# A change to a kernel

A Trainium2 kernel in raw Bass for eight cores. Each change is traced through the code before it is run; then its result is given, and at the end why.

## The reference

~~~python
import jax, jax.numpy as jnp
from jax import lax
import numpy as np
D_MODEL = 1024
BATCH = 8
SEQ = 2048
DEPTH = 1
D_MIX = D_MODEL
RET_WIDTH = D_MIX // 2
POOL_WIDTH = D_MIX - RET_WIDTH
RET_HEADS = 4
RET_HEAD_DIM = RET_WIDTH // RET_HEADS
RET_CHUNK = 128
ROPE_BASE = 10000.0
POOL_WINDOWS = (2, 4, 8, 16)
POOL_GROUPS = len(POOL_WINDOWS)
POOL_GROUP_DIM = POOL_WIDTH // POOL_GROUPS
IN_COLS = 4 * RET_WIDTH + POOL_WIDTH
N_GROUPS = 4
EXPERTS_PER_GROUP = 8
N_EXPERTS = N_GROUPS * EXPERTS_PER_GROUP
TOP_K_INNER = 2
D_EXPERT = 256
ALPHA = (2.0 * DEPTH) ** 0.25
BETA = (8.0 * DEPTH) ** -0.25
LN_EPS = 1e-5
kernel_name = "hymba_retention_pool_hiermoe_deepnorm_adaln"
def _layer_norm(x, w=None, b=None):
    xf = x.astype(jnp.float32)
    mu = jnp.mean(xf, axis=-1, keepdims=True)
    var = jnp.mean(jnp.square(xf - mu), axis=-1, keepdims=True)
    y = (xf - mu) * lax.rsqrt(var + LN_EPS)
    if w is not None:
        y = y * w.astype(jnp.float32) + b.astype(jnp.float32)
    return y.astype(x.dtype)
def _rotary(t, cos, sin):
    t1, t2 = jnp.split(t, 2, axis=-1)
    return jnp.concatenate([t1 * cos - t2 * sin, t1 * sin + t2 * cos], axis=-1)
def _retention(q, k, v):
    B, S, H, Dh = q.shape
    nc = S // RET_CHUNK
    lg = jnp.log1p(-jnp.exp2(-5.0 - jnp.arange(H, dtype=jnp.float32)))
    qc = q.reshape(B, nc, RET_CHUNK, H, Dh)
    kc = k.reshape(B, nc, RET_CHUNK, H, Dh)
    vc = v.reshape(B, nc, RET_CHUNK, H, Dh)
    i = jnp.arange(RET_CHUNK, dtype=jnp.float32)
    rel = i[:, None] - i[None, :]
    dmat = jnp.where(rel[None] >= 0, jnp.exp(jnp.maximum(rel, 0.0)[None] * lg[:, None, None]), 0.0)
    scores = jnp.einsum('bnchd,bnmhd->bnhcm', qc, kc) * dmat[None, None]
    intra = jnp.einsum('bnhcm,bnmhd->bnchd', scores, vc)
    k_decay = jnp.exp((RET_CHUNK - 1.0 - i)[None, :] * lg[:, None])
    kv = jnp.einsum('bnmhd,hm,bnmhe->nbhde', kc, k_decay, vc)
    chunk_decay = jnp.exp(RET_CHUNK * lg)[None, :, None, None]
    def step(state, kv_n):
        return state * chunk_decay + kv_n, state
    _, prev = lax.scan(step, jnp.zeros((B, H, Dh, Dh), jnp.float32), kv)
    q_decay = jnp.exp((i + 1.0)[:, None] * lg[None, :])
    cross = jnp.einsum('bnchd,nbhde,ch->bnche', qc, prev, q_decay)
    return (intra + cross).reshape(B, S, H, Dh)
def _multi_scale_pool(p):
    B, S, _ = p.shape
    pf = p.astype(jnp.float32)
    cs = jnp.concatenate([jnp.zeros((B, 1, POOL_WIDTH), jnp.float32), jnp.cumsum(pf, axis=1)], axis=1)
    t = jnp.arange(S)
    outs = []
    for g, w in enumerate(POOL_WINDOWS):
        lo_c, hi_c = g * POOL_GROUP_DIM, (g + 1) * POOL_GROUP_DIM
        csg = cs[:, :, lo_c:hi_c]
        upper = csg[:, 1:]
        lower = jnp.pad(csg[:, :S - w + 1], ((0, 0), (w - 1, 0), (0, 0)))
        count = jnp.minimum(t + 1, w).astype(jnp.float32)[None, :, None]
        outs.append((upper - lower) / count - pf[:, :, lo_c:hi_c])
    return jnp.stack(outs, axis=2)
def _hier_moe(u, w_group, b_group, w_router, b_router, w1, w3, w2):
    T = u.shape[0]
    gp = jax.nn.softmax((u @ w_group + b_group).astype(jnp.float32), axis=-1)
    g_prob, g_idx = lax.top_k(gp, 1)
    el = (u @ w_router + b_router).astype(jnp.float32).reshape(T, N_GROUPS, EXPERTS_PER_GROUP)
    sel = jnp.take_along_axis(el, g_idx[:, :, None], axis=1)[:, 0]
    top_v, top_i = lax.top_k(sel, TOP_K_INNER)
    cw = g_prob * jax.nn.softmax(top_v, axis=-1)
    within = jnp.einsum('tk,tke->te', cw, jax.nn.one_hot(top_i, EXPERTS_PER_GROUP, dtype=jnp.float32))
    gates = (jax.nn.one_hot(g_idx[:, 0], N_GROUPS, dtype=jnp.float32)[:, :, None] * within[:, None, :]).astype(u.dtype)
    y = jnp.zeros_like(u)
    for grp in range(N_GROUPS):
        h = jax.nn.silu(jnp.einsum('td,edf->tef', u, w1[grp])) * jnp.einsum('td,edf->tef', u, w3[grp])
        h = h * gates[:, grp, :, None]
        y = y + jnp.einsum('tef,efd->td', h, w2[grp])
    return y
def setup_inputs(seed: int = 0) -> dict:
    key = jax.random.key(seed)
    ks = jax.random.split(key, 24)
    D = D_MODEL
    nrm = jax.random.normal
    col_gain = jnp.concatenate([
        jnp.ones((2 * RET_WIDTH,), jnp.float32),
        jnp.full((RET_WIDTH,), BETA, jnp.float32),
        jnp.ones((RET_WIDTH,), jnp.float32),
        jnp.full((POOL_WIDTH,), BETA, jnp.float32),
    ])
    return {
        "x": nrm(ks[0], (BATCH, SEQ, D), jnp.float32),
        "c": nrm(ks[1], (BATCH, D), jnp.float32),
        "positions": jnp.broadcast_to(jnp.arange(SEQ, dtype=jnp.int32), (BATCH, SEQ)),
        "w_ada": nrm(ks[2], (DEPTH, D, 6 * D), jnp.float32) * D ** -0.5,
        "b_ada": 0.02 * nrm(ks[3], (DEPTH, 6 * D), jnp.float32),
        "w_in": nrm(ks[4], (DEPTH, D, IN_COLS), jnp.float32) * D ** -0.5 * col_gain,
        "ret_gn_w": 1.0 + 0.02 * nrm(ks[5], (DEPTH, RET_WIDTH), jnp.float32),
        "w_pool": nrm(ks[6], (DEPTH, POOL_GROUPS, POOL_GROUP_DIM, POOL_GROUP_DIM), jnp.float32) * POOL_GROUP_DIM ** -0.5,
        "pool_scale": 1.0 + 0.02 * nrm(ks[7], (DEPTH, POOL_WIDTH), jnp.float32),
        "w_out": nrm(ks[8], (DEPTH, D_MIX, D), jnp.float32) * D_MIX ** -0.5 * BETA,
        "ln1_w": 1.0 + 0.02 * nrm(ks[9], (DEPTH, D), jnp.float32),
        "ln1_b": 0.02 * nrm(ks[10], (DEPTH, D), jnp.float32),
        "w_group": nrm(ks[11], (DEPTH, D, N_GROUPS), jnp.float32) * D ** -0.5,
        "b_group": 0.01 * nrm(ks[12], (DEPTH, N_GROUPS), jnp.float32),
        "w_router": nrm(ks[13], (DEPTH, D, N_EXPERTS), jnp.float32) * D ** -0.5,
        "b_router": 0.01 * nrm(ks[14], (DEPTH, N_EXPERTS), jnp.float32),
        "w1": nrm(ks[15], (DEPTH, N_GROUPS, EXPERTS_PER_GROUP, D, D_EXPERT), jnp.float32) * D ** -0.5 * BETA,
        "w3": nrm(ks[16], (DEPTH, N_GROUPS, EXPERTS_PER_GROUP, D, D_EXPERT), jnp.float32) * D ** -0.5 * BETA,
        "w2": nrm(ks[17], (DEPTH, N_GROUPS, EXPERTS_PER_GROUP, D_EXPERT, D), jnp.float32) * D_EXPERT ** -0.5 * BETA,
        "ln2_w": 1.0 + 0.02 * nrm(ks[18], (DEPTH, D), jnp.float32),
        "ln2_b": 0.02 * nrm(ks[19], (DEPTH, D), jnp.float32),
    }
def reference(x, c, positions, w_ada, b_ada, w_in, ret_gn_w, w_pool, pool_scale, w_out,
              ln1_w, ln1_b, w_group, b_group, w_router, b_router, w1, w3, w2, ln2_w, ln2_b):
    B, S, D = x.shape
    inv_freq = ROPE_BASE ** (-jnp.arange(0, RET_HEAD_DIM, 2, dtype=jnp.float32) / RET_HEAD_DIM)
    ang = positions.astype(jnp.float32)[..., None] * inv_freq
    cos, sin = jnp.cos(ang)[:, :, None, :], jnp.sin(ang)[:, :, None, :]
    c_act = jax.nn.silu(c)
    for l in range(DEPTH):
        ada = (c_act @ w_ada[l] + b_ada[l])[:, None, :]
        shift1, scale1, gate1, shift2, scale2, gate2 = jnp.split(ada, 6, axis=-1)
        u = _layer_norm(x) * (1.0 + scale1) + shift1
        proj = u @ w_in[l]
        q, k, v, g, p = jnp.split(proj, [RET_WIDTH, 2 * RET_WIDTH, 3 * RET_WIDTH, 4 * RET_WIDTH], axis=-1)
        hs = (B, S, RET_HEADS, RET_HEAD_DIM)
        qr = _rotary(q.reshape(hs).astype(jnp.float32), cos, sin)
        kr = _rotary(k.reshape(hs).astype(jnp.float32), cos, sin) * RET_HEAD_DIM ** -0.5
        r = _retention(qr, kr, v.reshape(hs).astype(jnp.float32))
        r_mu = jnp.mean(r, axis=-1, keepdims=True)
        r_var = jnp.mean(jnp.square(r - r_mu), axis=-1, keepdims=True)
        r = ((r - r_mu) * lax.rsqrt(r_var + LN_EPS)).reshape(B, S, RET_WIDTH) * ret_gn_w[l]
        ret_out = jax.nn.silu(g) * r.astype(x.dtype)
        pooled = _multi_scale_pool(p).astype(x.dtype)
        pool_out = jnp.einsum('bsgc,gcd->bsgd', pooled, w_pool[l]).reshape(B, S, POOL_WIDTH) * pool_scale[l]
        mix = jnp.concatenate([ret_out, pool_out], axis=-1) @ w_out[l]
        x = _layer_norm(ALPHA * x + gate1 * mix, ln1_w[l], ln1_b[l])
        u2 = _layer_norm(x) * (1.0 + scale2) + shift2
        y = _hier_moe(u2.reshape(B * S, D), w_group[l], b_group[l], w_router[l], b_router[l],
                      w1[l], w3[l], w2[l]).reshape(B, S, D)
        x = _layer_norm(ALPHA * x + gate2 * y, ln2_w[l], ln2_b[l])
    return x
~~~

## The kernel

This version passes the check below. Parts that the changes do not touch are left out, as marked.

~~~python
import numpy as np
from contextlib import ExitStack
import concourse.bass as bass
import concourse.mybir as mybir
from concourse.bass_utils import run_bass_kernel_spmd
F32 = mybir.dt.float32
BF16 = mybir.dt.bfloat16
I32 = mybir.dt.int32
ALU = mybir.AluOpType
AF = mybir.ActivationFunctionType
AX = mybir.AxisListType
T = 2048
D = 1024
NT = 16
H = 4
NE = 32
ALPHA = 2.0 ** 0.25
LN_EPS = 1e-5
POOL_WINDOWS = (2, 4, 8, 16)
BIG = 1.0e9
TWO_PI = float(2.0 * np.pi)
CAP = 256
NOV = 15
NU = NE + NOV
# ... lines 25 to 30 stand in the diff
GRAN = 16
DMA_SEMS = {"sp": 24, "pool": 24}
class Prog:
# ... lines 34 to 39 stand in the diff
        self.regs = {}
    def region(self, name, off, n):
        self.reg[name] = (off, n)
    def _keys(self, name):
        r = self.reg.get(name)
        if r is None:
            return (name,)
        return range(r[0] // GRAN, (r[0] + r[1] + GRAN - 1) // GRAN)
    def _add(self, eng, fns, reads, writes, cost, mb, rank):
        if eng in ("act", "dve"):
            pr = [r for r in reads if r.startswith("pb")]
            reads = [r for r in reads if not r.startswith("pb")]
            writes = list(writes) + pr
        i = len(self.ops)
        preds = set()
        for name in reads:
            for k in self._keys(name):
# ... lines 57 to 59 left out
                s[1].append(i)
        for name in writes:
            for k in self._keys(name):
                s = self.state.setdefault(k, [None, []])
                if s[0] is not None:
                    preds.add(s[0])
                preds.update(s[1])
                self.state[k] = [i, []]
        preds.discard(i)
        self.ops.append([eng, fns, preds, cost, mb, rank])
        return i
# ... lines 71 to 79 stand in the diff
            self.bulk.append(i)
        return i
    def schedule(self):
        n = len(self.ops)
        succ = [[] for _ in range(n)]
        left = [0] * n
        for i, o in enumerate(self.ops):
            left[i] = len(o[2])
            for p in o[2]:
                succ[p].append(i)
        lat = {"pe": 0.45, "act": 0.2, "dve": 0.15, "pool": 0.25, "sp": 0.2}
# ... lines 91 to 93 left out
        for i in range(n):
            if not left[i]:
                ready[self.ops[i][0]].append(i)
# ... lines 97 to 100 left out
        while len(order) < n:
            best = None
            for e in ENGS:
# ... lines 104 to 106 left out
                c = min((self.ops[i][5] + i, i) for i in ready[e] if est[i] <= t0 + 0.02)
# ... lines 108 to 111 left out
            order.append(i)
            eng, _, _, cost, mb, _ = self.ops[i]
            self.starts[i] = (t0, cost)
            t0 = max(t0, est[i])
            if mb is None:
                free[e] = t0 + cost
# ... lines 118 to 136 left out
    def emit(self, nc, stack):
# ... lines 138 to 145 left out
        for i in order:
            eng, fns, preds, _, mb, _ = self.ops[i]
            sn = seen[eng]
            waits = {}
            need = [info[p] for p in preds]
            key = None
            if mb is not None:
                key = ("d", eng, nd[eng] % DMA_SEMS[eng])
# ... lines 154 to 168 left out
            if mb is None:
                cnt[eng] += 1
                info[i] = (eng, cnt[eng], dict(sn), len(info))
                streams[eng].append((list(waits.items()), fns, eng))
            else:
                dval[key] = dval.get(key, 0) + 16
                info[i] = (key, dval[key], dict(sn), len(info))
                streams[eng].append((list(waits.items()), fns, key))
        sems = {}
        for e in ENGS:
            sems[e] = stack.enter_context(nc.semaphore("s_" + e))
        for key in dval:
            sems[key] = stack.enter_context(nc.semaphore("d_%s_%d" % (key[1], key[2])))
# ... lines 182 to 204 left out
def _consts():
# ... lines 206 to 215 left out
    invf = (np.concatenate([inv_freq, inv_freq]) / (2 * np.pi))[:, None]
# ... lines 217 to 220 left out
    amat = np.zeros((128, 3, 4, 128), np.float64)
# ... lines 222 to 231 left out
    rcst = np.zeros((128, 288), np.float64)
    rcst[:, 0:128] = np.arange(128)[None, :]
    for k in range(2):
        for n in range(NT):
            rcst[:, 128 + k * NT + n] = k * T + n * 128 + m + 1.0
    rcst[:, 160:192] = 4096 * np.arange(32)[None, :]
    rcst[:, 192:256] = (32 * (np.arange(64) // 2) + np.arange(64) % 2)[None, :]
    rcst[:, 256:271] = np.arange(15)[None, :]
    rcst[:, 271] = m
    rcst[:, 272:279] = (CAP * np.arange(1, 8))[None, :]
    rcst[:, 279:281] = np.arange(2)[None, :]
# ... lines 243 to 246 left out
    small[:, 8:9] = invf
    f = lambda a: np.ascontiguousarray(a.astype(np.float32))
    return dict(rcst=f(rcst), tri=f(tri), ident=f(np.eye(128)), perm=f(perm), mask=f(mask.reshape(128, 512)),
                small=f(small), amat=f(amat.reshape(128, 1536))), cd
# ... lines 251 to 254 left out
def build_nc():
    consts, CD = _consts()
    nc = bass.Bass("TRN2", target_bir_lowering=False)
    def din(name, shape, dt=F32):
        return nc.dram_tensor(name, list(shape), dt, kind="ExternalInput").ap()
    x = din("x", [T, D])
    cols = din("cols", [128, 64])
    pos = din("pos", [1, T], I32)
    w_ada = din("w_ada", [128, 12 * 4096])
    w_in = din("w_in", [128, 5 * 4096])
    w_pool = din("w_pool", [128, 512])
    w_out = din("w_out", [128, 8192])
    ln1w = din("ln1w", [1, D]); ln1b = din("ln1b", [1, D])
    ln2w = din("ln2w", [1, D]); ln2b = din("ln2b", [1, D])
    wr = din("wr", [128, 288]); br = din("br", [1, 36])
    w123 = din("w123", [NE * 128, 6144])
    c_rt = din("rcst", [128, 288]); c_tri = din("tri", [128, 128])
    c_ident = din("ident", [128, 128]); c_perm = din("perm", [128, 128])
# ... lines 273 to 278 stand in the diff
    X, CAT, WO, S0 = 0, 16384, 24576, 28672
    st = ExitStack()
    with st:
        M = st.enter_context(nc.sbuf_tensor("M", [128, 50632], F32))
        RC = st.enter_context(nc.sbuf_tensor("RC", [128, 1552], F32))
        G2 = st.enter_context(nc.sbuf_tensor("G2", [128, 1024], F32))
        pps = [st.enter_context(nc.psum_tensor("pp%d" % i, [128, 1024], F32)) for i in range(4)]
# ... lines 286 to 291 left out
        def B(names, off, ncol, dt=F32, pat=None, **kw):
            for nm in (names if isinstance(names, (list, tuple)) else [names]):
                P.region(nm, off, ncol)
            v = M[:, off:off + ncol]
            if dt != F32:
                v = v.bitcast(dt)
            if pat:
                v = v.rearrange(pat, **kw)
            return v
# ... lines 301 to 305 left out
        def dve(fn, reads, writes, cost, **kw):
            return P.op("dve", fn, reads, writes, cost, **kw)
        def act(fn, reads, writes, cost, **kw):
            return P.op("act", fn, reads, writes, cost, **kw)
        def pe(fns, reads, writes, cost, **kw):
            return P.op("pe", fns, reads, writes, cost, **kw)
        ident = C(128); identb = C(64, BF16); permb = C(64, BF16)
        colsb = C(64)
        ccol, bcol, psc, gnc = colsb[:, 0:8], colsb[:, 8:56], colsb[:, 56:60], colsb[:, 60:64]
        adaCol = C(48); cbf = C(4, BF16); sm = C(16)
        vdec, epsq, invf = sm[:, 0:4], sm[:, 4:8], sm[:, 8:9]
        wr_sb = C(288).rearrange("p (k n) -> p k n", k=8)
        br_b = C(36); stat = C(256); gst_all = C(160); adaT = C(128); rcst = C(288); negh = C(4)
        wsl = {}
        for j, blk in enumerate(WORDER):
            wsl[blk] = B("win%d" % blk, X + j * 2048, 2048, BF16, "p (k n) -> p k n", k=8)
        uTb = [B(["uT%d_%d" % (i, k) for k in range(0)], X + 10240 + i * 2048, 2048, BF16, "p (k t) -> p k t", k=8) for i in range(2)]
        for i in range(2):
            for k in range(8):
                P.region("uT%d_%d" % (i, k), X + 10240 + i * 2048 + k * 256, 256)
        xn = [B("xn%d" % i, X + 14336 + i * 512, 512, BF16) for i in range(4)]
        ada = [B("ada%d" % i, (CAT + i * 2048) if i < 4 else (WO + (i - 4) * 2048), 2048, BF16, "p (k n) -> p k n", k=8) for i in range(6)]
        cat = []
        for t in range(NT):
            cat.append(B([], CAT + t * 512, 512, BF16, "p (k t) -> p k t", k=8))
            P.region("catlo%d" % t, CAT + t * 512, 256)
            P.region("cathi%d" % t, CAT + t * 512 + 256, 256)
        catall = M[:, CAT:CAT + 8192].bitcast(BF16).rearrange("p (n k t) -> p n k t", n=16, k=8)
        wout = B("wout", WO, 4096, BF16, "p (k d) -> p k d", k=8)
        for k in range(8):
            P.region("wout%d" % k, WO + k * 512, 512)
        s_ = S0
        cs_all = B([], s_, 2048); sn_all = B([], s_ + 2048, 2048)
        for b in range(4):
# ... lines 340 to 345 stand in the diff
        pooled = B([], s_ + 8448, 1024, BF16, "p (n g t) -> p n g t", n=4, g=4)
        for i in range(4):
            P.region("pooled%d" % i, s_ + 8448 + i * 256, 256)
        rt1 = [B("rt1%d" % i, s_ + 9472 + i * 512, 512) for i in range(2)]
        rt2 = [B("rt2%d" % i, s_ + 10496 + i * 512, 512) for i in range(2)]
        qb = [B("qb%d" % i, s_ + 11520 + i * 256, 256, BF16) for i in range(2)]
        qT = [B([], s_ + 12032 + i * 2048, 1024, BF16, "p (h t) -> p h t", h=4) for i in range(2)]
        krT = [B([], s_ + 13056 + i * 2048, 1024, BF16, "p (h t) -> p h t", h=4) for i in range(2)]
        for i in range(2):
            for h in range(4):
                P.region("q%d_%d" % (i, h), s_ + 12032 + i * 2048 + h * 256, 256)
                P.region("k%d_%d" % (i, h), s_ + 13056 + i * 2048 + h * 256, 256)
        NV = 6
        vt = [B("v%d" % i, s_ + 16128 + i * 256, 256, BF16) for i in range(NV)]
        kt = [B("kt%d" % i, s_ + 17664 + i * 256, 256, BF16) for i in range(2)]
        S = B("S", s_ + 18176, 512)
        prev = [B("prev%d" % i, s_ + 18688 + i * 256, 256, BF16) for i in range(2)]
        maskT = B("maskT", s_ + 19200, 512, F32, "p (h c) -> p h c", h=4)
        sT = [B("sT%d" % i, s_ + 19712 + i * 256, 256, BF16, "p (h c) -> p h c", h=4) for i in range(2)]
        sg = [B("sg%d" % i, s_ + 20224 + i * 256, 256, BF16) for i in range(2)]
# ... lines 366 to 408 stand in the diff
        act(lambda e: e.activation(out=cs_all, in_=cs_all, func=AF.Sin, scale=TWO_PI), ["cs%d" % b for b in range(4)], ["cs%d" % b for b in range(4)], 1.9)
        def ada_chunk(j):
            sl = j if j < 4 else 4 + j % 2
            bank = 6 + j % 2
            c0 = j * 4
            fns = []
            for i in range(4):
                for k in range(8):
                    fns.append(lambda e, i=i, k=k: e.matmul(pb(bank)[:, i:i + 1], lhsT=ada[sl][:, k, i * 128:(i + 1) * 128], rhs=cbf[:, k:k + 1],
                                                           start=(k == 0), stop=(k == 7)))
            pe(fns, ["cbf", "ada%d" % sl], ["pb%d" % bank], 3.6)
# ... lines 420 to 422 left out
            if addv:
                dve(lambda e: e.tensor_scalar(out=adaCol[:, c0:c0 + 4], in0=adaCol[:, c0:c0 + 4], scalar1=32.0, scalar2=None, op0=ALU.mult),
                    ["adaCol%d" % j], ["adaCol%d" % j], 0.12)
        def gate_row(j0, dst, key, mul):
# ... lines 427 to 435 left out
            act(lambda e: e.activation(out=dst, in_=pp(3), func=AF.Copy, scale=mul), ["pb6", "pb7"], [key], c_act(1024))
        def ln_tail(col0, key, eps, two=False):
            s1, s2, nm, rs = [stat[:, col0 + i:col0 + i + 1] for i in range(4)]
            dve(lambda e: e.tensor_scalar(out=nm, in0=s1, scalar1=-1.0 / 1024.0, scalar2=None, op0=ALU.mult), [key + "s1"], [key + "nm"], 0.13)
            dve(lambda e: e.scalar_tensor_tensor(out=rs, in0=s1, scalar=nm, in1=s2, op0=ALU.mult, op1=ALU.add), [key + "s1", key + "nm", key + "s2"], [key + "rs"], 0.15)
            dve(lambda e: e.tensor_scalar(out=rs, in0=rs, scalar1=1024.0 * eps, scalar2=None, op0=ALU.add), [key + "rs"], [key + "rs"], 0.13)
            P.op("pool", lambda e: e.tensor_tensor(out=rs, in0=rs, in1=negh[:, 0:1], op=ALU.pow), [key + "rs", "negh"], [key + "rs"], 0.65)
# ... lines 443 to 451 stand in the diff
            act(lambda e: e.activation(out=xn[i], in_=xb, func=AF.Copy, accum_out=stat[:, c0:c0 + 1]), [kx], ["xn%d" % i, key + "s1"], 1.25)
            nm, rs = ln_tail(c0, key, LN_EPS)
            dve(lambda e: e.tensor_scalar(out=xn[i], in0=xb, scalar1=nm, scalar2=rs, op0=ALU.add, op1=ALU.mult), [kx, key + "nm", key + "rs"], ["xn%d" % i], 0.81)
        def a1_block(b):
            u = uTb[b % 2]
            for j in range(4):
                bank = j % 2
# ... lines 459 to 471 left out
        def tok_proj(t, blk):
# ... lines 473 to 476 left out
            pe([lambda e, kc=kc: e.matmul(pb(bank), lhsT=u[:, kc, is_], rhs=wsl[blk][:, kc, :], start=(kc == 0), stop=(kc == 7)) for kc in range(8)],
               ["uT%d_%d" % (b % 2, kc) for kc in range(8)] + ["win%d" % blk], ["pb%d" % bank], 1.8)
            return bank
        def p_tile(t):
# ... lines 481 to 485 left out
            for g in range(4):
                gs = slice(g * 128, (g + 1) * 128)
                rhs = amat0[:, g, :] if t == 0 else amat[:, 0, g, :]
                fns.append(lambda e, gs=gs, rhs=rhs: e.matmul(pb(4)[:, gs], lhsT=pc[:, gs], rhs=rhs, start=True, stop=(t == 0)))
# ... lines 490 to 505 left out
        def rot(b, which, h):
# ... lines 507 to 511 left out
            bs = slice(b * 512, (b + 1) * 512)
# ... lines 513 to 518 left out
            dst = (qT if which == 0 else krT)[b % 2]
# ... lines 520 to 525 left out
        def ret_a(t):
# ... lines 527 to 540 left out
            if t < NT - 1:
# ... lines 542 to 544 left out
                dve(lambda e: e.tensor_tensor(out=kt[t % 2].rearrange("p (h d) -> p h d", h=4), in0=pbb(b0)[:, 0:512].rearrange("p (h d) -> p h d", h=4),
                                              in1=vdec.unsqueeze(2).to_broadcast([128, 4, 128]), op=ALU.mult),
                    ["pb%d" % b0, "sm"], ["kt%d" % (t % 2)], 0.69)
# ... lines 548 to 550 left out
                for h in range(4):
                    dve(lambda e, h=h: e.scalar_tensor_tensor(out=S[:, hsl[h]], in0=S[:, hsl[h]], scalar=CD[h], in1=pb(b2)[:, hsl[h]], op0=ALU.mult, op1=ALU.add),
# ... lines 553 to 556 left out
            for h in range(4):
                fns.append(lambda e, h=h: e.matmul(pb(7)[:, hsl[h]], lhsT=sT[t % 2][:, h, :], rhs=v[:, hsl[h]], start=True, stop=False))
                fns.append(lambda e, h=h: e.matmul(pb(7)[:, hsl[h]], lhsT=qr[:, h, is_], rhs=prev[t % 2][:, hsl[h]], start=False, stop=True))
# ... lines 560 to 568 left out
            dve(lambda e: e.tensor_tensor(out=gr, in0=gm.rearrange("p (h two) -> p h two", two=2)[:, :, 1], in1=epsq, op=ALU.add), gms + ["sm"], [gk + "r"], 0.15)
            P.op("pool", lambda e: e.tensor_tensor(out=gr, in0=gr, in1=negh, op=ALU.pow), [gk + "r", "negh"], [gk + "r"], 1.0)
            for h in range(4):
                dve(lambda e, h=h: e.tensor_scalar(out=rn[:, hsl[h]], in0=pb(7)[:, hsl[h]], scalar1=gm[:, 2 * h:2 * h + 1], scalar2=gr[:, h:h + 1],
                                                   op0=ALU.subtract, op1=ALU.mult), ["pb7", gk + "r"] + gms, ["rn"], 0.29)
            dve(lambda e: e.tensor_tensor(out=ro[t % 2], in0=rn, in1=sg[t % 2], op=ALU.mult), ["rn", "sg%d" % (t % 2)], ["ro%d" % (t % 2)], 0.69)
        def ret_b(t):
            hsl = [slice(h * 128, (h + 1) * 128) for h in range(4)]
            b3 = r_bank()
            pe([lambda e, h=h: e.transpose(out=pbb(b3)[:, hsl[h]], in_=ro[t % 2][:, hsl[h]], identity=identb) for h in range(4)],
# ... lines 579 to 605 stand in the diff
                    a1_tile(t + 4)
                if t % 2 == 1 and t < 16:
                    j = 4 + t // 2
                    ada_chunk(j)
                    if j + 2 < 12:
                        ada_load(j + 2)
                if b > 0:
                    v_tile(t - 4)
                    ret_a(t - 4)
                    if t - 5 >= 0:
                        ret_b(t - 5)
            pool_block(b)
# ... lines 618 to 624 stand in the diff
        sc2_b = B("sc2b", S0 + 8192, 1024); sh2_b = B("sh2b", S0 + 9216, 1024)
        junk = B("junk", S0 + 10240, 512, BF16)
        lgt_all = B([], S0 + 10752, 576, F32, "p (n c) -> p n c", n=16)
        for t in range(NT):
            P.region("lgt%d" % t, S0 + 10752 + t * 36, 36)
        P.region("lgt", S0 + 10752, 576)
        def a5_head():
            P.dma("pool", lambda e: e.dma_start(out=wout.rearrange("p k d -> p (k d)"), in_=w_out), writes=["wout"], mb=4.2)
            gate_row(4, gate_b, "gate_b", 1.0)
            for k in range(8):
                if k < 4:
                    dve(lambda e, k=k: e.scalar_tensor_tensor(out=wout[:, k, :], in0=wout[:, k, :], scalar=gnc[:, k:k + 1], in1=gate_b, op0=ALU.mult, op1=ALU.mult),
# ... lines 637 to 657 stand in the diff
                pe([lambda e, kc=kc, hh=hh: e.matmul(pb(2 * mp + hh), lhsT=cat[t][:, kc, :], rhs=wout[:, kc, hh * 512:(hh + 1) * 512],
                                                     start=(kc == 0), stop=(kc == 7)) for kc in range(8)],
                   ["catlo%d" % t, "cathi%d" % t, "wout"], [mk[hh]], 1.8)
# ... lines 661 to 667 stand in the diff
            dve(lambda e: e.scalar_tensor_tensor(out=at, in0=at, scalar=rs, in1=ln1b_b, op0=ALU.mult, op1=ALU.add, accum_out=stat[:, c2:c2 + 1]),
                ["ln1b", k1 + "rs"], [ka, k2 + "s1"], 1.32)
            act(lambda e: e.activation(out=junk, in_=at, func=AF.Square, accum_out=stat[:, c2 + 1:c2 + 2]), [ka], ["junk", k2 + "s2"], 1.25)
            nm2, rs2 = ln_tail(c2, k2, LN_EPS)
            xq = xn2[i]
            kx = "xn2%d" % i
            dve(lambda e: e.scalar_tensor_tensor(out=xq, in0=at, scalar=nm2, in1=sc2_b, op0=ALU.add, op1=ALU.mult), [ka, "sc2b", k2 + "nm"], [kx], 1.24)
            dve(lambda e: e.scalar_tensor_tensor(out=xq, in0=xq, scalar=rs2, in1=sh2_b, op0=ALU.mult, op1=ALU.add), ["sh2b", k2 + "rs"], [kx], 1.24)
            P.dma("pool", lambda e: e.dma_start(out=u2d[t * 128:(t + 1) * 128, :], in_=xq), reads=[kx], writes=["u2d%d" % t], mb=0.5)
            for hf in range(2):
                pe([lambda e, kc=kc: e.transpose(out=pb(2 + kc // 4)[:, (kc % 4) * 128:(kc % 4 + 1) * 128], in_=xq[:, kc * 128:(kc + 1) * 128], identity=ident)
                    for kc in range(hf * 4, hf * 4 + 4)], [kx, "ident"], ["pb%d" % (2 + hf)], 0.8)
            act(lambda e: e.activation(out=u2f[i].rearrange("p k t -> p (k t)"), in_=pp(1), func=AF.Copy), ["pb2", "pb3"], ["u2f%d" % i], c_act(1024))
            pe([lambda e, kc=kc: e.matmul(pb(4)[:, 0:36], lhsT=u2f[i][:, kc, :], rhs=wr_sb[:, kc, :], start=(kc == 0), stop=(kc == 7)) for kc in range(8)],
               ["u2f%d" % i, "wr"], ["pb4"], 2.6)
            dve(lambda e: e.tensor_tensor(out=lgt_all[:, t, :], in0=pb(4)[:, 0:36], in1=br_b, op=ALU.add), ["pb4", "brb"], ["lgt%d" % t], 0.19)
        wbase = [S0 + 12080, S0 + 15152, CAT, CAT + 3072, CAT + 6144, CAT + 9216, S0 + 18224]
        wflat = [B("w%d" % i, o, 3072, BF16) for i, o in enumerate(wbase)]
# ... lines 686 to 688 left out
        ug = [B("ug%d" % i, S0 + i * 512, 512, BF16) for i in range(2 * NUG)]
        IX = S0 + 4096
        gidx = B([], IX, 96, I32); sidx = B([], IX + 96, 96, I32); gslot = B([], IX + 192, 96); widx = B("widx", IX + 288, 16, I32)
        for nm, off in (("gidx", 0), ("sidx", 96), ("gslot", 192)):
            P.region(nm + "sta", IX + off, 64)
            P.region(nm + "ovr", IX + off + 64, 32)
        uTg = [B([], S0 + 4400 + i * 1024, 1024, BF16, "p (k t) -> p k t", k=8) for i in range(2)]
        for i in range(2):
            for a in range(2):
                P.region("uTg%d%d" % (i, a), S0 + 4400 + i * 1024 + a * 512, 512)
        hT = [B("hT%d" % i, S0 + 6448 + i * 256, 256, BF16, "p (c t) -> p c t", c=2) for i in range(2)]
        s_t = [B("s_t%d" % i, S0 + 6960 + i * 512, 512) for i in range(2)]
        yst = [B("yst%d" % i, S0 + 7984 + i * 1024, 1024) for i in range(4)]
        seq = list(range(11))
        rest = list(range(11, NE))
        ov = list(range(NE, NU))
# ... lines 705 to 720 left out
        def sg_(off, ncol, dt=F32):
            v = M[:, Q + off:Q + off + ncol]
            return v.bitcast(dt) if dt != F32 else v
        def onehot(c0, n, table, ps, first, last, cc):
            i = cc % 2
            cs = slice(c0, c0 + 4)
# ... lines 727 to 798 left out
        def slots_out(n, ps, c0, key, off):
# ... lines 800 to 804 left out
            cs = slice(c0, c0 + n)
# ... lines 806 to 814 left out
        def route_over():
# ... lines 816 to 824 left out
            def dw(fn, rd=(), cost=0.6, wr=("rW",)):
                dve(fn, ["rW"] + list(rd), list(wr), cost)
# ... lines 827 to 830 left out
            dm(lambda e: e.tensor_tensor(out=cmp7, in0=totS.unsqueeze(2).to_broadcast([128, 32, 7]),
                                         in1=thr7.unsqueeze(1).to_broadcast([128, 32, 7]), op=ALU.is_gt), ["rcst"], 0.4)
            dm(lambda e: e.tensor_reduce(out=cpad[0][:, 16:48], in_=cmp7, axis=AX.X, op=ALU.add), (), 0.4)
            dm(lambda e: e.tensor_copy(out=ovn, in_=cpad[0][:, 16:48]))
            for i, s in enumerate((1, 2, 4, 8, 16)):
# ... lines 836 to 838 left out
            dm(lambda e: e.tensor_tensor(out=obase, in0=incl, in1=ovn, op=ALU.subtract))
            bo = lambda ap_: ap_.unsqueeze(1).to_broadcast([128, 15, 32])
            i15 = io15.unsqueeze(2).to_broadcast([128, 15, 32])
            dw(lambda e: e.tensor_tensor(out=ow1, in0=i15, in1=bo(obase), op=ALU.is_ge), ["rcst", "rg"])
            dw(lambda e: e.tensor_tensor(out=ow2, in0=i15, in1=bo(incl), op=ALU.is_lt), ["rcst", "rg"])
            dw(lambda e: e.tensor_tensor(out=ow1, in0=ow1, in1=ow2, op=ALU.mult))
            dw(lambda e: e.tensor_tensor(out=ow2, in0=ow1, in1=bo(obase), op=ALU.mult), ["rg"])
            dw(lambda e: e.tensor_reduce(out=wob[:, 0:15], in_=ow2, axis=AX.X, op=ALU.add))
            dw(lambda e: e.tensor_tensor(out=ow1, in0=ow1, in1=bo(ep1), op=ALU.mult), ["rcst"])
            dw(lambda e: e.tensor_reduce(out=weo[:, 0:15], in_=ow1, axis=AX.X, op=ALU.add))
            dw(lambda e: e.tensor_tensor(out=wob[:, 0:15], in0=io15, in1=wob[:, 0:15], op=ALU.subtract), ["rcst"], 0.16)
            dw(lambda e: e.tensor_scalar(out=wz[:, 0:15], in0=weo[:, 0:15], scalar1=16.0, scalar2=-15.0, op0=ALU.mult, op1=ALU.add), (), 0.16)
            dw(lambda e: e.tensor_tensor(out=wob[:, 0:15], in0=wob[:, 0:15], in1=wz[:, 0:15], op=ALU.add), (), 0.16)
            dw(lambda e: e.scalar_tensor_tensor(out=iotaO.rearrange("p (o x) -> p o x", x=2), in0=wob[:, 0:15].unsqueeze(2).to_broadcast([128, 15, 2]), scalar=2.0,
                                                in1=io2.unsqueeze(1).to_broadcast([128, 15, 2]), op0=ALU.mult, op1=ALU.add), ["rcst"], 0.2, ["iotaO"])
            dw(lambda e: e.tensor_scalar(out=wz[:, 0:15], in0=weo[:, 0:15], scalar1=0.5, scalar2=1.0e6, op0=ALU.is_lt, op1=ALU.mult), (), 0.2)
            dw(lambda e: e.tensor_scalar(out=weo[:, 0:15], in0=weo[:, 0:15], scalar1=-1.0, scalar2=128.0, op0=ALU.add, op1=ALU.mult), (), 0.2)
            dw(lambda e: e.scalar_tensor_tensor(out=weo[:, 0:15], in0=weo[:, 0:15], scalar=pcol, in1=wz[:, 0:15], op0=ALU.add, op1=ALU.add), ["rcst"], 0.2)
            dve(lambda e: e.tensor_copy(out=widx[:, 0:15], in_=weo[:, 0:15]), ["rW"], ["widx"], 0.2)
            for c in range(8):
                onehot(c * 4, NHO, iotaO, 7, c == 0, c == 7, c)
            slots_out(NHO, 7, 64, "ovr", S0 + 9264)
        def load_w(s):
            if s >= NU:
# ... lines 863 to 877 stand in the diff
            a5(2 * i + 1)
        ret_b(15)
        for s in range(2):
            load_w(s)
        route_head()
        route_group(0)
        for t in range(8, NT):
# ... lines 885 to 896 left out
        slots_out(NHI, 5, 0, "sta", S0 + 9008)
        for i in range(2 * NUG):
            P.op("pool", lambda e, i=i: e.memset(ug[i], 0.0), [], ["ug%d" % i], 0.4)
        def gather(s):
# ... lines 901 to 903 left out
            for tt in range(2):
                b_ = (s % NUG) * 2 + tt
                col = u * 2 + tt
                P.dma("pool", lambda e, b_=b_, col=col: e.indirect_dma_start(
                    out=ug[b_], out_offset=None, in_=u2d, in_offset=bass.IndirectOffsetOnAxis(ap=gidx[:, col:col + 1], axis=0),
                    bounds_check=P.regs["bt"], oob_is_err=False),
                    reads=["gidx" + ("sta" if u < NE else "ovr")] + ["u2d%d" % n for n in range(NT)], writes=["ug%d" % b_], mb=0.15, cost=1.05)
# ... lines 911 to 926 left out
        def stage1(s):
            sl = s % NSLOT
# ... lines 929 to 936 left out
        def stage2(s):
            sl = s % NSLOT
            pr = s % 2
            u = seq[s]
            for tt in range(2):
# ... lines 942 to 951 left out
                P.dma("pool", lambda e, yb=yb, col=col: e.indirect_dma_start(
                    out=ytok, out_offset=bass.IndirectOffsetOnAxis(ap=sidx[:, col:col + 1], axis=0), in_=yst[yb], in_offset=None,
                    bounds_check=P.regs["by"], oob_is_err=False),
                    reads=["sidx" + ("sta" if u < NE else "ovr"), "yst%d" % yb], writes=["ytok_%d_%d" % (s, tt)], mb=0.3, cost=1.05)
# ... lines 956 to 977 left out
        for n in range(NT):
            P.dma("pool", lambda e, n=n: e.dma_start(out=acc[n], in_=ytok[n * 128:(n + 1) * 128, :], accum_op=ALU.add),
                  reads=ally, writes=["acc%d" % n])
        for n in range(NT):
# ... lines 982 to 985 left out
            k1 = "F%d" % n
# ... lines 987 to 999 left out
def kernel(x, c, positions, w_ada, b_ada, w_in, ret_gn_w, w_pool, pool_scale, w_out,
# ... lines 1001 to 1010 left out
    shared = dict(
        w_ada=f(rows(w_ada[0], 12)).reshape(128, 12 * 4096), w_in=f(win).reshape(128, 5 * 4096),
        w_pool=f(np.asarray(w_pool[0]).transpose(1, 0, 2)).reshape(128, 512),
        w_out=f(np.asarray(w_out[0]).reshape(8, 128, D).transpose(1, 0, 2)).reshape(128, 8192),
        ln1w=f(ln1_w[0])[None, :], ln1b=f(ln1_b[0])[None, :], ln2w=f(ln2_w[0])[None, :], ln2b=f(ln2_b[0])[None, :],
        wr=f(np.concatenate([np.asarray(w_router[0]), np.asarray(w_group[0])], axis=1).reshape(8, 128, 36).transpose(1, 0, 2)).reshape(128, 288),
        br=f(np.concatenate([np.asarray(b_router[0]), np.asarray(b_group[0])]))[None, :],
        w123=f(np.concatenate([
# ... lines 1019 to 1035 left out
~~~

## The check

Each version is built for the chip and then run in the instruction-level simulator with its race detector on. The run must end, and the outputs must be finite and agree with the reference within bounds. A version can fail by a data race, a semaphore race, a deadlock, NaN or inf, wrong values, a read of memory that it has not written, or a refusal by the build. The simulator fills memory that was never written with NaN and refuses most reads of bytes that still belong to an earlier tile.

## Change 1, to the kernel above

~~~diff
--- before.py
+++ after.py
@@ -25,6 +25,7 @@
 NHI = 64
 NHO = 2 * NOV
 NSLOT = 7
+STAGED = [u for u in range(6, NE) if u % 3]
 NUG = 4
 WORDER = (4, 1, 0, 2, 3)
 ENGS = ("pe", "act", "dve", "pool", "sp")
@@ -34,6 +35,7 @@
     def __init__(self):
         self.ops = []
         self.bulk = []
+        self.stg = []
         self.reg = {}
         self.state = {}
         self.bounds = []
@@ -71,9 +73,10 @@
     def op(self, eng, fn, reads=(), writes=(), cost=0.3, rank=0.0):
         fns = fn if isinstance(fn, list) else [fn]
         return self._add(eng, fns, reads, writes, cost, None, rank)
-    def dma(self, eng, fn, reads=(), writes=(), mb=0.5, cost=None, rank=0.0, chain=0):
+    def dma(self, eng, fn, reads=(), writes=(), mb=0.5, cost=None, rank=0.0, chain=0, after=()):
         c = cost if cost is not None else (0.45 if eng == "sp" else 0.7)
         i = self._add(eng, [fn], reads, writes, c, mb, rank)
+        self.ops[i][2].update(after)
         if chain:
             if len(self.bulk) >= chain:
                 self.ops[i][2].add(self.bulk[-chain])
@@ -273,6 +276,7 @@
     c_mask = din("mask", [128, 512]); c_small = din("small", [128, 16]); c_amat = din("amat", [128, 1536])
     out = nc.dram_tensor("out", [T, D], F32, kind="ExternalOutput").ap()
     u2d = nc.dram_tensor("u2d", [T, D], BF16, kind="Internal").ap()
+    wbf = nc.dram_tensor("wbf", [len(STAGED) * 128, 6144], BF16, kind="Internal").ap()
     ytok = nc.dram_tensor("ytok", [2 * T, D], F32, kind="Internal").ap()
     P = Prog()
     P.bounds += [("bw", NE * 128 - 1), ("bt", T - 1), ("by", 2 * T - 1)]
@@ -340,6 +344,7 @@
             P.region("cs%d" % b, s_ + b * 512, 512)
             P.region("sn%d" % b, s_ + 2048 + b * 512, 512)
         xin = [B("xin%d" % i, s_ + 4096 + i * 1024, 1024) for i in range(2)]
+        xie = [B("xie%d" % i, s_ + 12032 + i * 1024, 1024) for i in range(4)]
         amat = B("amat", s_ + 6144, 1024, F32, "p (k g t) -> p k g t", k=2, g=4)
         wpool = B("wpool", s_ + 7168, 256, BF16, "p (g d) -> p g d", g=4)
         ptok = [B("ptok%d" % i, s_ + 7424 + i * 512, 512) for i in range(2)]
@@ -366,43 +371,50 @@
         ro = [B("ro%d" % i, s_ + 20736 + i * 256, 256, BF16) for i in range(2)]
         rn = B("rn", s_ + 21248, 512)
         amat0 = B("amat0", s_ + 21248, 512, F32, "p (g t) -> p g t", g=4)
-        permf = B("permf", s_ + 11520, 128)
-        t_posi = B("posi", s_ + 9472, 512, I32); t_posf = B("posf", s_ + 9984, 512)
+        t_posi = B("posi", s_ + 9472, 512, I32)
         t_rr = B("rr", s_ + 10496, 512); t_nf = B("nf", s_ + 11008, 512)
         gate_b = G2[:, 0:1024]
         def ada_load(j):
             sl = j if j < 4 else 4 + j % 2
-            P.dma("pool", lambda e: e.dma_start(out=ada[sl].rearrange("p k n -> p (k n)"), in_=w_ada[:, j * 4096:(j + 1) * 4096]),
+            P.dma("pool", lambda e: e.dma_start(out=ada[sl].rearrange("p k n -> p (k n)"), in_=w_ada[:, j * 4096:(j + 1) * 4096], max_dma_last_dim=1024),
                   writes=["ada%d" % sl], mb=2.0, chain=2)
         def win_load(blk):
             j = WORDER.index(blk)
-            P.dma("pool", lambda e: e.dma_start(out=wsl[blk].rearrange("p k n -> p (k n)"), in_=w_in[:, j * 4096:(j + 1) * 4096]),
+            P.dma("pool", lambda e: e.dma_start(out=wsl[blk].rearrange("p k n -> p (k n)"), in_=w_in[:, j * 4096:(j + 1) * 4096], max_dma_last_dim=1024),
                   writes=["win%d" % blk], mb=2.0, chain=2)
+        def x_buf(t):
+            return (xie[t], "xie%d" % t) if t < 4 else (xin[t % 2], "xin%d" % (t % 2))
         def x_load(t):
-            P.dma("sp", lambda e: e.dma_start(out=xin[t % 2], in_=x[t * 128:(t + 1) * 128, :]), writes=["xin%d" % (t % 2)])
+            xb, kx = x_buf(t)
+            P.dma("sp", lambda e: e.dma_start(out=xb, in_=x[t * 128:(t + 1) * 128, :]), writes=[kx])
         P.op("pool", lambda e: e.memset(negh, -0.5), [], ["negh"], 0.1)
         P.dma("sp", lambda e: e.dma_start(out=colsb, in_=cols), writes=["colsb"], mb=0.03)
-        for j in range(4):
+        for j in (0, 2):
             ada_load(j)
         P.dma("sp", lambda e: e.dma_start(out=ident, in_=c_ident), writes=["ident"], mb=0.06)
         P.dma("sp", lambda e: e.dma_start(out=sm, in_=c_small), writes=["sm"], mb=0.01)
         P.op("act", lambda e: e.activation(out=cbf, in_=ccol, func=AF.Silu), ["colsb"], ["cbf"], 1.5)
         dve(lambda e: e.tensor_copy(out=identb, in_=ident), ["ident"], ["identb"], 0.23)
+        for t in range(4):
+            x_load(t)
+        ada_load(1)
+        ada_load(3)
+        early = P.bulk[-1]
         win_load(4)
-        win_load(2)
+        posi = cs_all.bitcast(I32)
+        P.dma("sp", lambda e: e.dma_start(out=posi, in_=pos.partition_broadcast(128)), writes=["cs%d" % b for b in range(4)], mb=1.0)
         for b in range(4):
             bs = slice(b * 512, (b + 1) * 512)
-            P.dma("sp", lambda e, bs=bs: e.dma_start(out=t_posi, in_=pos[:, bs].partition_broadcast(128)), writes=["posi"], mb=0.25)
-            dve(lambda e: e.tensor_copy(out=t_posf, in_=t_posi), ["posi"], ["posf"], 0.43)
-            for dst, key, off in ((sn_all, "sn%d" % b, 0.0), (cs_all, "cs%d" % b, 0.25)):
+            dve(lambda e, bs=bs: e.tensor_copy(out=sn_all[:, bs], in_=posi[:, bs]), ["cs%d" % b], ["sn%d" % b], 0.43)
+            for dst, key, off in ((cs_all, "cs%d" % b, 0.25), (sn_all, "sn%d" % b, 0.0)):
                 d_ = dst[:, bs]
-                dve(lambda e, off=off: e.tensor_scalar(out=t_rr, in0=t_posf, scalar1=invf[:, 0:1], scalar2=off, op0=ALU.mult, op1=ALU.add),
-                    ["posf", "sm"], ["rr"], 0.49)
-                dve(lambda e: e.tensor_copy(out=t_posi, in_=t_rr), ["rr", "posf"], ["posi"], 0.43)
+                dve(lambda e, off=off, bs=bs: e.tensor_scalar(out=t_rr, in0=sn_all[:, bs], scalar1=invf[:, 0:1], scalar2=off, op0=ALU.mult, op1=ALU.add),
+                    ["sn%d" % b, "sm"], ["rr"], 0.49)
+                dve(lambda e: e.tensor_copy(out=t_posi, in_=t_rr), ["rr"], ["posi"], 0.43)
                 dve(lambda e: e.tensor_copy(out=t_nf, in_=t_posi), ["posi"], ["nf"], 0.43)
-                dve(lambda e: e.tensor_tensor(out=t_rr, in0=t_rr, in1=t_nf, op=ALU.subtract), ["rr", "nf"], ["rr"], 0.69)
+                dve(lambda e: e.tensor_tensor(out=t_rr, in0=t_rr, in1=t_nf, op=ALU.subtract), ["nf"], ["rr"], 0.69)
                 dve(lambda e: e.tensor_single_scalar(out=t_nf, in_=t_rr, scalar=0.5, op=ALU.is_gt), ["rr"], ["nf"], 0.43)
-                dve(lambda e: e.tensor_tensor(out=t_rr, in0=t_rr, in1=t_nf, op=ALU.subtract), ["rr", "nf"], ["rr"], 0.69)
+                dve(lambda e: e.tensor_tensor(out=t_rr, in0=t_rr, in1=t_nf, op=ALU.subtract), ["nf"], ["rr"], 0.69)
                 dve(lambda e: e.tensor_single_scalar(out=t_nf, in_=t_rr, scalar=-0.5, op=ALU.is_lt), ["rr"], ["nf"], 0.43)
                 dve(lambda e, d_=d_: e.tensor_tensor(out=d_, in0=t_rr, in1=t_nf, op=ALU.add), ["rr", "nf"], [key], 0.69)
         act(lambda e: e.activation(out=sn_all, in_=sn_all, func=AF.Sin, scale=TWO_PI), ["sn%d" % b for b in range(4)], ["sn%d" % b for b in range(4)], 3.2)
@@ -443,9 +455,9 @@
             return nm, rs
         def a1_tile(t):
             i = t % 4
-            xb = xin[t % 2]
-            kx = "xin%d" % (t % 2)
-            x_load(t)
+            xb, kx = x_buf(t)
+            if t >= 4:
+                x_load(t)
             c0 = (t % 16) * 4
             key = "A%d" % t
             act(lambda e: e.activation(out=xn[i], in_=xb, func=AF.Square, accum_out=stat[:, c0 + 1:c0 + 2]), [kx], ["xn%d" % i, key + "s2"], 1.25)
@@ -579,27 +591,41 @@
                ["ro%d" % (t % 2), "identb"], ["pb%d" % b3], 0.5)
             act(lambda e: e.activation(out=cat[t][:, 0:4, :], in_=pbb(b3)[:, 0:512].rearrange("p (h t) -> p h t", h=4), func=AF.Copy),
                 ["pb%d" % b3], ["catlo%d" % t], 0.62)
-        for j in range(4):
+        for j in (0, 2, 1, 3):
             ada_chunk(j)
         for t in range(4):
             a1_tile(t)
-        P.dma("sp", lambda e: e.dma_start(out=amat0, in_=c_amat[:, 0:512]), writes=["amat0"], mb=0.25)
-        P.dma("sp", lambda e: e.dma_start(out=amat.rearrange("p k g t -> p (k g t)"), in_=c_amat[:, 512:1536]), writes=["amat"], mb=0.5)
-        P.dma("pool", lambda e: e.dma_start(out=wpool.rearrange("p g d -> p (g d)"), in_=w_pool), writes=["wpool"], mb=0.25)
+        late = [P.bulk[2]]
+        P.dma("pool", lambda e: e.dma_start(out=permb, in_=c_perm), writes=["permb"], mb=0.06)
+        P.dma("pool", lambda e: e.dma_start(out=wpool.rearrange("p g d -> p (g d)"), in_=w_pool), writes=["wpool"], mb=0.25, after=late)
+        P.dma("sp", lambda e: e.dma_start(out=amat0, in_=c_amat[:, 0:512]), writes=["amat0"], mb=0.25, after=late)
+        P.dma("sp", lambda e: e.dma_start(out=amat.rearrange("p k g t -> p (k g t)"), in_=c_amat[:, 512:1536]), writes=["amat"], mb=0.5, after=late)
         a1_block(0)
         win_load(1)
         win_load(0)
+        win_load(2)
         win_load(3)
-        P.dma("sp", lambda e: e.dma_start(out=permf, in_=c_perm), writes=["permf"], mb=0.06)
-        dve(lambda e: e.tensor_copy(out=permb, in_=permf), ["permf"], ["permb"], 0.23)
-        P.dma("sp", lambda e: e.dma_start(out=maskT.rearrange("p h c -> p (h c)"), in_=c_mask), writes=["maskT"], mb=0.25)
+        lastw = [P.bulk[-2]]
+        P.dma("sp", lambda e: e.dma_start(out=maskT.rearrange("p h c -> p (h c)"), in_=c_mask), writes=["maskT"], mb=0.25, after=[early])
         P.op("pool", lambda e: e.memset(S, 0.0), [], ["S"], 0.5)
         ada_load(4)
         ada_load(5)
+        gate = [0]
+        def stage_w(after):
+            i = len(P.stg)
+            if i >= len(STAGED):
+                return
+            u = STAGED[i]
+            P.stg.append(P.dma("pool", lambda e: e.dma_start(out=wbf[i * 128:(i + 1) * 128, :], in_=w123[u * 128:(u + 1) * 128, :], max_dma_last_dim=1024), writes=["wb%d" % u], mb=4.2, after=after))
+            if i:
+                P.ops[P.stg[-1]][2].add(P.stg[-2])
         for b in range(4):
             for i in range(4):
                 t = b * 4 + i
+                if t >= 4:
+                    stage_w([gate[0]])
                 p_tile(t)
+                gate[0] = len(P.ops) - 1
                 rot(b, 1, i)
                 rot(b, 0, i)
                 if b < 3:
@@ -618,7 +644,7 @@
             if b < 3:
                 a1_block(b + 1)
         acc = [B("acc%d" % t, X + t * 1024, 1024) for t in range(NT)]
-        xin2 = [B("xin2%d" % i, S0 + i * 1024, 1024) for i in range(2)]
+        xin2 = [B("xin2%d" % i, o, 1024) for i, o in enumerate((S0, S0 + 1024, X + 14336, X + 15360))]
         xn2 = [B("xn2%d" % i, S0 + 2048 + i * 1024, 1024) for i in range(2)]
         u2f = [B("u2f%d" % i, S0 + 4096 + i * 1024, 1024, F32, "p (k t) -> p k t", k=8) for i in range(2)]
         ln1w_b = B("ln1w", S0 + 6144, 1024); ln1b_b = B("ln1b", S0 + 7168, 1024)
@@ -637,21 +663,21 @@
                         ["gate_b", "colsb"], ["wout%d" % k], 1.2)
                 else:
                     dve(lambda e, k=k: e.tensor_tensor(out=wout[:, k, :], in0=wout[:, k, :], in1=gate_b, op=ALU.mult), ["gate_b"], ["wout%d" % k], 1.2)
-            P.dma("sp", lambda e: e.dma_start(out=ln1w_b, in_=ln1w.partition_broadcast(128)), writes=["ln1w"])
-            P.dma("sp", lambda e: e.dma_start(out=ln1b_b, in_=ln1b.partition_broadcast(128)), writes=["ln1b"])
+            P.dma("sp", lambda e: e.dma_start(out=ln1w_b, in_=ln1w.partition_broadcast(128)), writes=["ln1w"], after=lastw)
+            P.dma("sp", lambda e: e.dma_start(out=ln1b_b, in_=ln1b.partition_broadcast(128)), writes=["ln1b"], after=lastw)
             act(lambda e: e.activation(out=ln1w_b, in_=ln1w_b, func=AF.Copy, scale=32.0), ["ln1w"], ["ln1w"], c_act(1024))
             gate_row(8, sc2_b, "sc2b", 1.0)
             gate_row(6, sh2_b, "sh2b", 1.0)
             gate_row(10, gate_b, "gate_b", 1.0 / ALPHA)
-            P.dma("sp", lambda e: e.dma_start(out=rcst, in_=c_rt), writes=["rcst"], mb=0.13)
-            P.dma("sp", lambda e: e.dma_start(out=wr_sb.rearrange("p k n -> p (k n)"), in_=wr), writes=["wr"], mb=0.15)
-            P.dma("sp", lambda e: e.dma_start(out=br_b, in_=br.partition_broadcast(128)), writes=["brb"], mb=0.02)
+            P.dma("sp", lambda e: e.dma_start(out=rcst, in_=c_rt), writes=["rcst"], mb=0.13, after=lastw)
+            P.dma("sp", lambda e: e.dma_start(out=wr_sb.rearrange("p k n -> p (k n)"), in_=wr), writes=["wr"], mb=0.15, after=lastw)
+            P.dma("sp", lambda e: e.dma_start(out=br_b, in_=br.partition_broadcast(128)), writes=["brb"], mb=0.02, after=lastw)
         def a5(t):
             i = t % 2
-            xb = xin2[i]
+            xb = xin2[t % 4]
             at = acc[t]
             ka = "acc%d" % t
-            P.dma("sp", lambda e: e.dma_start(out=xb, in_=x[t * 128:(t + 1) * 128, :]), writes=["xin2%d" % i])
+            P.dma("sp", lambda e: e.dma_start(out=xb, in_=x[t * 128:(t + 1) * 128, :]), writes=["xin2%d" % (t % 4)])
             mp = 3 if (t >= 8 and t % 2) else 0
             mk = ["pb%d" % (2 * mp), "pb%d" % (2 * mp + 1)]
             for hh in range(2):
@@ -661,7 +687,7 @@
             c1, c2 = 64 + t * 4, 128 + t * 4
             k1, k2 = "L%d" % t, "M%d" % t
             dve(lambda e: e.scalar_tensor_tensor(out=at, in0=xb, scalar=ALPHA, in1=pp(mp), op0=ALU.mult, op1=ALU.add, accum_out=stat[:, c1:c1 + 1]),
-                ["xin2%d" % i] + mk, [ka, k1 + "s1"], 1.32)
+                ["xin2%d" % (t % 4)] + mk, [ka, k1 + "s1"], 1.32)
             act(lambda e: e.activation(out=junk, in_=at, func=AF.Square, accum_out=stat[:, c1 + 1:c1 + 2]), [ka], ["junk", k1 + "s2"], 1.25)
             nm, rs = ln_tail(c1, k1, LN_EPS)
             dve(lambda e: e.scalar_tensor_tensor(out=at, in0=at, scalar=nm, in1=ln1w_b, op0=ALU.add, op1=ALU.mult), ["ln1w", k1 + "nm"], [ka], 1.24)
@@ -863,15 +889,20 @@
                 return
             u = seq[s]
             sl = s % NSLOT
-            if u < NE:
-                P.dma("pool", lambda e: e.dma_start(out=wflat[sl], in_=w123[u * 128:(u + 1) * 128, :]), writes=["w%d" % sl], mb=3.1)
+            if u in STAGED:
+                i = STAGED.index(u)
+                P.dma("sp", lambda e: e.dma_start(out=wflat[sl], in_=wbf[i * 128:(i + 1) * 128, :]), reads=["wb%d" % u], writes=["w%d" % sl], mb=1.6)
+            elif u < NE:
+                P.dma("pool", lambda e: e.dma_start(out=wflat[sl], in_=w123[u * 128:(u + 1) * 128, :], max_dma_last_dim=1024), writes=["w%d" % sl], mb=3.1)
             else:
                 P.dma("pool", lambda e: e.indirect_dma_start(
                     out=wflat[sl], out_offset=None, in_=w123, in_offset=bass.IndirectOffsetOnAxis(ap=widx[:, u - NE:u - NE + 1], axis=0),
                     bounds_check=P.regs["bw"], oob_is_err=False), reads=["widx"], writes=["w%d" % sl], mb=0.6, cost=1.05)
         a5_head()
         for i in range(4):
+            stage_w([gate[0]])
             v_tile(12 + i)
+            gate[0] = len(P.ops) - 1
             ret_a(12 + i)
             ret_b(11 + i)
             a5(2 * i)
~~~

### Trace

1. The diff, hunk by hunk.
 - `STAGED` lists experts; `self.stg`; `dma` gains `after`, added to the predecessor set.
 - `wbf`, a DRAM bf16 tensor of `len(STAGED) * 128` rows by 6144.
 - `xie0..3` at `s_ + 12032 + i * 1024`; `permf` and `posf` go.
 - `ada_load` and `win_load` gain `max_dma_last_dim=1024`; `x_buf` picks `xie` for tiles 0 to 3; the ada and window loads are reordered.
 - Positions arrive once, in `cs_all` seen as int32; the angle loop reads `sn_all`.
 - `permb` is loaded directly by Pool; `late`, `early` and `lastw` delay small loads.
 - `stage_w` copies w123 rows into `wbf`; it is called in the block loop and in the tail loop.
 - `xin2` has four slots, two at X+14336 and X+15360.
 - `load_w` reads `wbf` through SP for staged experts.

2. Do the `after` indices exist? The bulk order is ada0, ada2, ada1, ada3, win4, then win1, win0, win2, win3. `P.bulk[2]` is ada1, `early` is ada3, and `P.bulk[-2]` after win3 is win2. Each is an earlier op than its user. `gate[0]` is set at the end of `p_tile(t)`, so at t=4 it names an op of `p_tile(3)`. Every edge points backwards and `schedule` counts it in `left`, so no cycle can form.

3. Positions: does a write to cs destroy what sn still needs? For b=0, `posi[:, 0:512]` goes to `sn_all[:, 0:512]`. The cs pass reads sn0 and writes cs0; the second pass, offset 0.0, reads sn0 still holding positions and writes sn0 last. Blocks 1 to 3 of posi sit in cs1..cs3, untouched until their own trip. The dropped "rr" reads stay covered: those ops write "rr", and `_add` takes the last writer and the readers as predecessors for a write. The dropped "posf" has no reader left. Sin over cs waits for all four names.

4. `xie`: its words s_+12032 to 16128 are those of q0, k0, q1, k1. `x_load(0..3)` is traced first, `a1_tile(0..3)` reads "xie0..3", and `rot` writes q and k later. `_keys` maps each name to 16-word granules, so the write of q0_0 waits for the reads of xie0. Tile 4 uses `xin[0]`, with `x_load(4)` issued inside `a1_tile`. Nothing is unordered here.

5. `permb` and engines: the load casts F32 to BF16 from Pool, and the Trainium skill's DMA page ties a cast to SWDGE, which is GpSimd. `stage_w` casts on Pool too. The new SP load goes from `wbf` bf16 to `wflat` bf16, with no cast. Row lengths 4096 and 6144 divide by 1024, in 4 and 6 pieces. How the builder treats the option is not printed.

6. `xin2`: slot 2 at X+14336 is acc14 and slot 3 at X+15360 is acc15. Do they collide? Slot 2 serves t=2, 6, 10, 14. acc14 is written only by `a5(14)`, whose in0 is `xin2[2]` and whose output has the same address, element for element. All of slot 2's earlier reads are tracked through the granules. t=15 is the same with slot 3. Before that the words held xn0..xn3, whose last transposes are tracked readers. An exact in-place operation is not the partial overlap that misorders two ports. This closes.

7. Is the staged copy ordered with its use? For u=7, `stage_w` writes "wb7" and `load_w` reads "wb7"; with no region the key is the name itself, so the reader has the writer as predecessor. `load_w` thus waits for the complete increment, provided that writer exists.

8. Does each staged expert have a writer? `STAGED = [u for u in range(6, NE) if u % 3]` with NE=32: 26 values 6..31 less the multiples 6, 9, 12, 15, 18, 21, 24, 27, 30, nine of them, leaves 17: 7, 8, 10, 11, 13, 14, 16, 17, 19, 20, 22, 23, 25, 26, 28, 29, 31.
 `wbf` has 17*128 = 2176 rows.

9. Calls of `stage_w`: each call appends one entry, `i = len(P.stg)`, with no inner loop. In the block loop `if t >= 4` gives t=4, 5, ..., 15, which is 12 calls: i=0 (u=7) at t=4, i=6 (u=16) at t=10, i=11 (u=23) at t=15. The tail loop `for i in range(4): stage_w([gate[0]])` gives 4: i=12 (25), 13 (26), 14 (28), 15 (29). Total 16. i=16, u=31, rows 2048 to 2175, would need a seventeenth call.

10. Could an omitted line make that call? `stage_w` is a new name, and unchanged lines belong to the version before, where it did not exist. All additions stand in the diff. Nothing else writes `wbf`; only the DMA in `stage_w` has it as output.

11. Is u=31 loaded? `rest = list(range(11, NE))` includes 31. The merge into `seq` is left out, but the output needs every expert. `load_w` at that position finds `u in STAGED`, i=16, and issues the SP DMA from `wbf[2048:2176]` with `reads=["wb31"]`. `state` has no writer for that key, so the only predecessors are those of the slot. The DMA reads bytes no instruction has written, on every schedule. If the read is let through, those bytes are NaN, the weights of slot `w%d` become NaN, and expert 31's products follow.

12. Remaining changes: `load_w(0)` and `load_w(1)` use u=0 and 1, not staged; u=6 is a multiple of 3 and goes straight to w123. The chain `P.ops[P.stg[-1]][2].add(P.stg[-2])` points backwards. The slots of `wflat` are guarded by name and region for both issuing engines.

13. Weighing: steps 2 to 7 close. Steps 8 to 11 give a certain fault: 17 staged experts, 16 staging copies, and a load of rows 2048 to 2175 of `wbf` that were never written. It is not an ordering matter, so no race report should precede it. The forecast is a read of unwritten memory, with NaN as its next visible form if the simulator reports only values.

Verdict before the run: it reads memory that it has not written, or goes out of bounds (chance of passing: 4 in 100).

### Result

The version produced NaN or inf.

~~~text
NonfiniteError: wbf has 786432 nan elements, 100%
~~~

## Trying a fix

Steps 8 to 11 found it: 786432 is 128 times 6144, one expert's block of `wbf`, and 100% NaN fits rows 2048 to 2175, expert 31. A seventeenth `stage_w` call is needed; starting at t=3 keeps all 17 experts staged, which shortening `STAGED` would not.

~~~diff
--- before.py
+++ after.py
@@ -623,5 +623,5 @@
             for i in range(4):
                 t = b * 4 + i
-                if t >= 4:
+                if t >= 3:
                     stage_w([gate[0]])
                 p_tile(t)
~~~

The block loop now makes 13 calls and the tail loop 4, so i runs from 0 to 16 and "wb31" gains a writer before its load. At t=3 `gate[0]` already names the last op of `p_tile(2)`, so the new edge points backwards. No buffer is added. The remaining risk is a second fault behind the NaN, such as wrong values in the late expert slots. Chance of passing: 90 in 100.

The patched version passed the check.

The run confirms that a seventeenth copy closes the fault; the patched version was not run on a chip. The patch cures it and adds no more order than the change's own gate and chain. Because the extra call comes first, each of the other sixteen copies is made one call earlier and waits on an earlier gate: expert 7's on `p_tile(2)` instead of `p_tile(3)`, and so on.

## Why change 1 failed

The rule comes from the code: `load_w` takes any expert `if u in STAGED` from `wbf`, so every member needs its own `stage_w` call. A dependency on a name without a writer holds nothing back. Before the change every expert came from the input `w123`, so no copy could be missing. A chip would be harmed too, by the code: expert 31 would run on whatever bytes that DRAM held (not run).

The trace in hindsight. The forecast of the trace was right, and steps 8 to 11 decided it. Step 13 put the unwritten read first and NaN as "its next visible form"; the NaN report is what was printed.
Step 6 is false in "acc14 is written only by `a5(14)`": the later `dma_start(out=acc[n], ...)` with `accum_op=ALU.add` writes it as well.
Step 11 rested on the left-out merge into `seq`; the message and the passing run settle that doubt. Step 6 also leaned on left-out lines for the readers of xn0 to xn3. Step 5 left `max_dma_last_dim` open, and the patched version keeps it. The trace named no second fault, and the run showed none.

To carry over. When a change adds a staging buffer filled by one call per item, count the list's members and the calls over all loops, and check that the consumer's branch takes only items whose copy was issued.
